# A change to a kernel

A Trainium2 kernel in raw Bass for eight cores. Each change is traced through the code before it is run; then its result is given, and at the end why.

## The inputs

From the reference program:

~~~python
D_MODEL = 2048
BATCH = 16
SEQ = 256
DEPTH = 1
DEC_BATCH = 4
DEC_SEQ = 2048
PAST_LEN = 256
GRID_W = 64
ATT_HEAD_DIM = 64
V_HEAD_DIM = 2 * ATT_HEAD_DIM
ATT_WIDTH = D_MODEL // 2
N_ATT_HEADS = ATT_WIDTH // V_HEAD_DIM
QK_WIDTH = N_ATT_HEADS * 2 * ATT_HEAD_DIM
SGU_WIDTH = D_MODEL // 2
SGU_GROUP_DIM = 128
N_SGU_GROUPS = SGU_WIDTH // SGU_GROUP_DIM
CHUNK = 128
MIX_WIDTH = ATT_WIDTH + SGU_WIDTH
IN_WIDTH = 2 * QK_WIDTH + ATT_WIDTH + 2 * SGU_WIDTH
D_FF = 4 * D_MODEL
Q_BLOCK = 128
ROPE_BASE = 10000.0
EPS = 1e-6
kernel_name = "hybrid_diffattn_sgu_dit_step"
def setup_inputs(seed: int = 0) -> dict:
    key = jax.random.key(seed)
    ks = jax.random.split(key, 24)
    f32 = jnp.float32
    nrm = lambda k, s, sc: jax.random.normal(k, s, f32) * sc
    L, D = DEPTH, D_MODEL
    return {
        "x_prompt": nrm(ks[0], (BATCH, SEQ, D), 1.0),
        "x_sample": nrm(ks[1], (DEC_BATCH, DEC_SEQ, D), 1.0),
        "cache_k": nrm(ks[2], (DEC_BATCH, L, PAST_LEN, N_ATT_HEADS, 2, ATT_HEAD_DIM), 1.0),
        "cache_v": nrm(ks[3], (DEC_BATCH, L, PAST_LEN, N_ATT_HEADS, V_HEAD_DIM), 1.0),
        "c": nrm(ks[4], (DEC_BATCH, D), 1.0),
        "c_ctx": nrm(ks[5], (D,), 1.0),
        "w_ada": nrm(ks[6], (L, D, 6 * D), 0.5 * D ** -0.5),
        "b_ada": nrm(ks[7], (L, 6 * D), 0.02),
        "norm1_w": 1.0 + nrm(ks[8], (L, D), 0.02),
        "norm2_w": 1.0 + nrm(ks[9], (L, D), 0.02),
        "w_in": nrm(ks[10], (L, D, IN_WIDTH), D ** -0.5),
        "q_norm_w": 1.0 + nrm(ks[11], (L, ATT_HEAD_DIM), 0.02),
        "k_norm_w": 1.0 + nrm(ks[12], (L, ATT_HEAD_DIM), 0.02),
        "lambda_q1": nrm(ks[13], (L, ATT_HEAD_DIM), 0.1),
        "lambda_k1": nrm(ks[14], (L, ATT_HEAD_DIM), 0.1),
        "lambda_q2": nrm(ks[15], (L, ATT_HEAD_DIM), 0.1),
        "lambda_k2": nrm(ks[16], (L, ATT_HEAD_DIM), 0.1),
        "subln_w": 1.0 + nrm(ks[17], (L, V_HEAD_DIM), 0.02),
        "sgu_norm_w": 1.0 + nrm(ks[18], (L, SGU_WIDTH), 0.02),
        "w_s": nrm(ks[19], (L, N_SGU_GROUPS, CHUNK, CHUNK), CHUNK ** -0.5),
        "b_s": 1.0 + nrm(ks[20], (L, N_SGU_GROUPS, CHUNK), 0.01),
        "w_o": nrm(ks[21], (L, MIX_WIDTH, D), MIX_WIDTH ** -0.5),
        "w_ff1": nrm(ks[22], (L, D, D_FF), D ** -0.5),
        "w_ff2": nrm(ks[23], (L, D_FF, D), D_FF ** -0.5),
    }
~~~

## The kernel

This version passes the check below. Parts that the changes do not touch are left out, as marked.

~~~python
import math
from contextlib import ExitStack
import numpy as np
import concourse.bass as bass
import concourse.mybir as mybir
from concourse.bass_utils import run_bass_kernel_spmd
F32 = mybir.dt.float32
BF16 = mybir.dt.bfloat16
AF = mybir.ActivationFunctionType
ALU = mybir.AluOpType
D = 2048
NCORES = 8
EPS = 1e-6
LAM_INIT = 0.8 - 0.6 * math.exp(-0.3 * 0)
NTOK = 1536
NALL = 2560
NKEY = 2816
HALF = 768
class _Node:
    __slots__ = ("eng", "signal", "dma")
class Sched:
    def __init__(self, nc, es):
        self.nc = nc
        self.es = es
        self.eng = {"pe": nc.tensor, "act": nc.scalar, "dve": nc.vector, "pool": nc.gpsimd, "sp": nc.sync}
        self.esem = {e: es.enter_context(nc.semaphore("c_" + e)) for e in self.eng}
        self.cnt = {e: 0 for e in self.eng}
        self.dsem = {}
        self.dcnt = {}
        self.waited = {e: {} for e in self.eng}
        self.last_w = {}
        self.readers = {}
    def _wait(self, eng, sem_name, sem, val):
        if self.waited[eng].get(sem_name, 0) >= val:
            return
        self.eng[eng].wait_ge(sem, val)
        self.waited[eng][sem_name] = val
    def add(self, eng, fn, reads=(), writes=(), key=None):
# ... lines 39 to 49 left out
        for d in deps.values():
            if d.eng == "pe" and eng == "pe" and not d.dma and key is None:
                continue
            self._wait(eng, d.signal[0], d.signal[1], d.signal[2])
        ins = fn(self.eng[eng])
        node = _Node()
        node.eng = eng
        node.dma = key is not None
        if key is not None:
            name = "d_" + str(key)
            if name not in self.dsem:
                self.dsem[name] = self.es.enter_context(self.nc.semaphore(name))
# ... lines 62 to 64 left out
            node.signal = (name, self.dsem[name], 16 * self.dcnt[name])
        else:
            self.cnt[eng] += 1
            ins.then_inc(self.esem[eng], 1)
# ... lines 69 to 75 left out
    def fence(self):
        out = []
        for f in self.eng:
            if self.cnt[f] > 0:
                nd = _Node()
                nd.eng, nd.dma, nd.signal = f, False, ("c_" + f, self.esem[f], self.cnt[f])
                out.append(nd)
        for name, sem in self.dsem.items():
            nd = _Node()
            nd.eng, nd.dma, nd.signal = "sp", True, (name, sem, 16 * self.dcnt[name])
            out.append(nd)
        return out
    def nodes(self, keys):
        out = {}
        for k in keys:
            w = self.last_w.get(k)
            if w is not None:
                out[id(w)] = w
            for nd in self.readers.get(k, ()):
                out[id(nd)] = nd
        return list(out.values())
    def seed(self, keys, nodes):
        for k in keys:
            self.readers[k] = list(nodes)
    def barrier(self, engines=("pe", "act", "dve", "pool", "sp")):
        for e in engines:
            for f in self.eng:
                if self.cnt[f] > 0:
                    self._wait(e, "c_" + f, self.esem[f], self.cnt[f])
            for name, sem in self.dsem.items():
                self._wait(e, name, sem, 16 * self.dcnt[name])
        self.last_w = {}
        self.readers = {}
class Bump:
    def __init__(self, t, off, end):
        self.t, self.off, self.end = t, off, end
    def take(self, n, dt=BF16):
        w = n * (2 if dt == F32 else 1)
        assert self.off + w <= self.end, (self.off, w, self.end)
        ap = self.t[:, self.off:self.off + w]
        self.off += w
        return ap.bitcast(F32) if dt == F32 else ap
class Ring:
    def __init__(self, name, tiles):
        self.name = name
        self.tiles = tiles
        self.i = 0
    def next(self):
        j = self.i % len(self.tiles)
        self.i += 1
        return self.tiles[j], (self.name, j)
def build_program():
    nc = bass.Bass("TRN2", target_bir_lowering=False)
    def din(name, shape):
        return nc.dram_tensor(name, list(shape), F32, kind="ExternalInput").ap()
    def dout(name, shape):
        return nc.dram_tensor(name, list(shape), F32, kind="ExternalOutput").ap()
# ... lines 133 to 143 left out
    gsc = nc.dram_tensor("gate_rows", [4, D], F32)
    def flat(t):
        return t.rearrange("p k n -> p (k n)")
    def xrows(tt):
        if tt < 4:
            return xp[tt * 128:(tt + 1) * 128, :]
        return xs[(tt - 4) * 128:(tt - 3) * 128, :]
    def yrows(tt):
        if tt < 4:
            return yp[tt * 128:(tt + 1) * 128, :]
        return ys[(tt - 4) * 128:(tt - 3) * 128, :]
# ... lines 155 to 157 left out
def _body(nc, top, L):
    globals().update({k: v for k, v in L.items() if k not in ("nc", "top")})
    with top:
        S = Sched(nc, top)
        A = S.add
        def sbt(es, name, shape, dt=F32):
            return es.enter_context(nc.sbuf_tensor(name, list(shape), dt))
        def pst(es, name, shape, dt=F32):
            return es.enter_context(nc.psum_tensor(name, list(shape), dt))
# ... lines 167 to 175 left out
        def p6_next():
            j = p6_i[0] % 6
            p6_i[0] += 1
            return p6_tiles[j], p6_names[j]
# ... lines 180 to 190 left out
        def sguT_ap(g, c0, n):
            return shr[:, g * NTOK + c0:g * NTOK + c0 + n]
# ... lines 193 to 206 left out
        with ExitStack() as p0:
# ... lines 208 to 229 left out
            A("act", lambda e: e.activation(out=scT[:].rearrange("p k r -> p (k r)"), in_=cT_t[:], func=AF.Silu), reads=["cT_t"], writes=["scT"])
            for blk in range(8):
                wt, wr = wa.next()
                A("pool", lambda e, wt=wt, blk=blk: e.dma_start(out=flat(wt[:]), in_=w_adaA[blk, :, :]), writes=[wr], key=wr)
                pt, pr = pg.next()
                def mm(e, wt=wt, pt=pt):
                    for kc in range(16):
                        ins = e.matmul(pt[0:2, :], lhsT=scT[:, kc, :], rhs=wt[:, kc, :], start=(kc == 0), stop=(kc == 15))
                    return ins
                A("pe", mm, reads=[wr, "scT"], writes=[pr])
                A("dve", lambda e, pt=pt, blk=blk: e.tensor_tensor(out=mod[0:2, blk * 512:(blk + 1) * 512], in0=pt[0:2, :],
                                                                    in1=mod[0:2, blk * 512:(blk + 1) * 512], op=ALU.add),
                  reads=[pr, ("mod", blk)], writes=[("mod", blk)])
            for ci, (chunk, dst) in enumerate([(0, S1), (1, A1)]):
                pt, pr = pg.next()
                def tr(e, pt=pt, chunk=chunk):
                    for kc in range(16):
                        c0 = chunk * D + kc * 128
                        ins = e.transpose(pt[:, kc * 2:kc * 2 + 2], mod[0:2, c0:c0 + 128], identf[0:2, 0:2])
                    return ins
# ... lines 250 to 256 left out
        MODC = [("modc", i) for i in range(2)]
        def norm_stats(src_ap, src_res, xn_ring):
            sa, sar = st_a.next()
            xn, xnr = xn_ring.next()
            A("act", lambda e: e.activation(out=xn[:], in_=src_ap, func=AF.Square, accum_out=sa[:, 0:1]), reads=[src_res], writes=[xnr, sar])
            A("act", lambda e: e.activation(out=sa[:, 1:2], in_=sa[:, 0:1], func=AF.Sqrt, bias=epsc[:, 0:1], scale=1.0 / D),
              reads=[sar, "epsc"], writes=[sar])
            A("dve", lambda e: e.reciprocal(out=sa[:, 2:3], in_=sa[:, 1:2]), reads=[sar], writes=[sar])
            A("dve", lambda e: e.tensor_scalar(out=xn[:], in0=src_ap, scalar1=sa[:, 2:3], scalar2=None, op0=ALU.mult),
              reads=[src_res, sar], writes=[xnr])
            return xn, xnr
        def norm_tr(xn, xnr, Acol, Scol, r, dst, dst_res, col0):
            for q in range(2):
                pt, pr = pT.next()
                def tr(e, pt=pt, q=q):
                    for j in range(8):
                        kc = q * 8 + j
                        ins = e.transpose(pt[:, j * 128:(j + 1) * 128], xn[:, kc * 128:(kc + 1) * 128], identb[:])
                    return ins
                A("pe", tr, reads=[xnr, "identb"], writes=[pr])
                for j in range(8):
                    kc = q * 8 + j
                    if q == 0:
                        A("act", lambda e, pt=pt, j=j, kc=kc: e.activation(out=dst(kc, col0, 128), in_=pt[:, j * 128:(j + 1) * 128], func=AF.Identity,
                                                                          bias=Scol[:, kc, r:r + 1], scale=Acol[:, kc, r:r + 1]),
                          reads=[pr] + MODC, writes=[(dst_res, kc)])
                    else:
                        A("dve", lambda e, pt=pt, j=j, kc=kc: e.tensor_scalar(out=dst(kc, col0, 128), in0=pt[:, j * 128:(j + 1) * 128],
                                                                             scalar1=Acol[:, kc, r:r + 1], scalar2=Scol[:, kc, r:r + 1],
                                                                             op0=ALU.mult, op1=ALU.add),
                          reads=[pr] + MODC, writes=[(dst_res, kc)])
        with ExitStack() as pf:
            hT_own = sbt(pf, "hT_own", [128, 16, NTOK], BF16)
            def hTs(kc, c0, n):
                if c0 < NTOK:
                    return hT_own[:, kc, c0:c0 + n]
                return shr[:, kc * 1024 + (c0 - NTOK):kc * 1024 + (c0 - NTOK) + n]
            with ExitStack() as pn:
# ... lines 295 to 297 left out
                for tt in range(20):
# ... lines 299 to 301 left out
                    if prev is not None:
                        norm_tr(prev[0], prev[1], A1, S1, 0 if prev[2] < 4 else 1, hTs, ("hT", prev[2]), prev[2] * 128)
                    prev = cur
                norm_tr(prev[0], prev[1], A1, S1, 1, hTs, ("hT", prev[2]), prev[2] * 128)
                S.barrier()
            ARENA = 50700
            arena = sbt(pf, "arena", [128, ARENA], BF16)
            if True:
                ar = Bump(arena, 0, ARENA)
                def tk3(a_, b_, dt=BF16):
                    return ar.take(a_ * b_, dt).rearrange("p (a b) -> p a b", b=b_)
                wsm = Ring("wsm", [tk3(16, 128) for i in range(5)])
                W_END = ar.off
# ... lines 315 to 338 left out
                def pj_next():
                    j = pj_i[0] % 3
                    pj_i[0] += 1
                    return pj_tiles[j], pj_names[j]
                class Posts:
                    def __init__(self):
                        self.t = 0
                        self.q = []
                        self.n = 0
                    def post(self, delay, fn):
                        self.q.append((self.t + delay, self.n, fn))
                        self.n += 1
                    def tick(self):
                        self.t += 1
                        while True:
                            due = [x for x in self.q if x[0] <= self.t]
                            if not due:
                                return
                            x = min(due)
                            self.q.remove(x)
                            x[2]()
                    def flush(self):
                        while self.q:
                            self.tick()
                FP = Posts()
                MP = Posts()
                pm_held = [None]
                def pm_free():
                    fn, pm_held[0] = pm_held[0], None
                    if fn is not None:
                        fn()
                def pm_use(emit, consume):
                    pm_free()
                    emit()
                    pm_held[0] = consume
                    FP.post(2, lambda: pm_free() if pm_held[0] is consume else None)
                wslab = {}
                def w_dma(h, kind):
                    wt, wr = wsm.next()
                    row = {"q": 0, "k": 8, "v": 16}[kind] + h
                    A("pool", lambda e: e.dma_start(out=flat(wt[:]), in_=w_in[row, :, :]), writes=[wr], key=wr)
                    wslab[(h, kind)] = (wt, wr)
                def c_dma(h):
                    kt, kr = ckb.next()
                    A("pool", lambda e: e.dma_start(out=kt[:], in_=ck[:, h * 128:(h + 1) * 128].rearrange("(t p) n -> p t n", p=128)), writes=[kr], key=kr)
                    wslab[(h, "c")] = (kt, kr)
                ada_slots = {}
                ada_i = [0]
                def ada_dma(k):
                    wt, wr = wa2.next()
                    A("pool", lambda e: e.dma_start(out=flat(wt[:]), in_=w_adaB[k, :, :]), writes=[wr], key=wr)
                    ada_slots[k] = (wt, wr)
                def ada_unit():
                    k = ada_i[0]
                    if k >= 64:
                        return
                    ada_i[0] += 1
                    ci, j = k // 16, k % 16
                    wt, wr = ada_slots.pop(k)
                    if ci < 2:
                        dst = S2 if ci == 0 else A2
                        def mm(e):
                            for kc in range(16):
                                ins = e.matmul(pm[:, 0:2], lhsT=wt[:, kc, :], rhs=scT[:, kc, :], start=(kc == 0), stop=(kc == 15))
                            return ins
                        pm_use(lambda: A("pe", mm, reads=[wr, "scT"], writes=[pmr]),
                               lambda: A("dve", lambda e: e.tensor_tensor(out=dst[:, j, :], in0=pm[:, 0:2], in1=badaT_t[:, ci * 32 + 2 * j:ci * 32 + 2 * j + 2], op=ALU.add),
                                         reads=[pmr, "badaT_t"], writes=[("modc2", ci, j)]))
                        if k == 31:
                            def fin():
                                for r in range(2):
                                    A("dve", lambda e, r=r: e.scalar_tensor_tensor(out=A2[:, :, r], in0=A2[:, :, r], scalar=1.0, in1=nw2_t[:], op0=ALU.add, op1=ALU.mult),
                                      reads=[("modc2", 1, jj) for jj in range(16)] + ["nw2_t"], writes=[("modc2", 1, jj) for jj in range(16)])
                            FP.post(4, fin)
                    else:
                        gi = ci - 2
                        mt, mr = mch.next()
                        A("sp", lambda e: e.dma_start(out=mt[:], in_=badaG[gi, :, j * 128:(j + 1) * 128]), writes=[mr], key=mr)
                        def mm(e):
                            for kc in range(16):
                                ins = e.matmul(pm[0:2, 0:128], lhsT=scT[:, kc, :], rhs=wt[:, kc, :], start=(kc == 0), stop=(kc == 15))
                            return ins
                        def fin():
                            A("dve", lambda e: e.tensor_tensor(out=mt[:], in0=pm[0:2, 0:128], in1=mt[:], op=ALU.add), reads=[pmr, mr], writes=[mr])
                            A("sp", lambda e: e.dma_start(out=gsc[2 * gi:2 * gi + 2, j * 128:(j + 1) * 128], in_=mt[:]), reads=[mr], writes=[("gsc", gi, j)], key=("gsc", k % 2))
                        pm_use(lambda: A("pe", mm, reads=[wr, "scT"], writes=[pmr]), fin)
                    if k + 3 < 64:
                        FP.post(4, lambda: ada_dma(k + 3))
                def blk_chain(h, kind, tb, pt, pr):
                    p = h % 2
                    wcol = 0 if kind == "q" else 1
                    c0 = tb * 512
                    st = {}
                    def c1():
                        sq, sqr = tb_ring.next()
                        A("act", lambda e: e.activation(out=sq[:], in_=pt[:], func=AF.Square), reads=[pr], writes=[sqr])
                        st["sq"] = (sq, sqr)
                    def c2():
                        sq, sqr = st["sq"]
                        pm_use(lambda: A("pe", lambda e: e.matmul(pm[:], lhsT=bones[:], rhs=sq[:], start=True, stop=True), reads=[sqr, "bones"], writes=[pmr]), c3)
                    def c3():
                        rs, rsr = tf.next()
                        A("act", lambda e: e.activation(out=rs[:], in_=pm[:], func=AF.Ln, bias=epsc[:, 0:1], scale=1.0), reads=[pmr, "epsc"], writes=[rsr])
                        A("act", lambda e: e.activation(out=rs[:], in_=rs[:], func=AF.Exp, scale=-0.5), reads=[rsr], writes=[rsr])
                        st["rs"] = (rs, rsr)
                    def c4():
                        rs, rsr = st["rs"]
                        zt, zr = tf.next() if tb == 0 else tb_ring.next()
                        A("dve", lambda e: e.scalar_tensor_tensor(out=zt[:], in0=pt[:], scalar=qkw_t[:, wcol:wcol + 1], in1=rs[:], op0=ALU.mult, op1=ALU.mult),
                          reads=[pr, rsr, "qkw"], writes=[zr])
                        st["z"] = (zt, zr)
                    def c5():
                        zt, zr = st["z"]
                        if tb == 0:
                            if kind == "q":
                                A("act", lambda e: e.activation(out=qz[p][:, 0:512], in_=zt[:], func=AF.Copy), reads=[zr], writes=[("q", p, 0)])
                            else:
                                A("dve", lambda e: e.tensor_copy(out=kT[p][:, 0:512], in_=zt[:]), reads=[zr], writes=[("kT", p, 0)])
                                def tr(e):
                                    for j in range(4):
                                        ins = e.transpose(pm[:, j * 128:(j + 1) * 128], zt[:, j * 128:(j + 1) * 128], identf[:])
                                    return ins
# ... lines 461 to 467 left out
                    def c7():
                        so, sor = tf.next()
                        A("act", lambda e: e.activation(out=so[:], in_=pm[:], func=AF.Copy), reads=[pmr], writes=[sor])
                        A("sp", lambda e: e.dma_start(out=sk[:, h * 128:(h + 1) * 128].rearrange("(t p) n -> p t n", p=128), in_=so[:].rearrange("p (t n) -> p t n", n=128)),
                          reads=[sor], key=sor)
                    def c6():
                        if tb == 0:
                            return
                        t1, t1r = st["t1"]
                        t2, t2r = tf.next()
                        r0 = (tb - 1) * 512
                        A("dve", lambda e: e.tensor_tensor(out=t2[:], in0=pt[:], in1=sinT[:, r0:r0 + 512], op=ALU.mult), reads=[pr, "sinT"], writes=[t2r])
                        if kind == "k":
                            A("dve", lambda e: e.tensor_tensor(out=kT[p][:, c0:c0 + 512], in0=t1[:], in1=t2[:], op=ALU.add), reads=[t1r, t2r], writes=[("kT", p, tb)])
                        else:
                            A("dve", lambda e: e.tensor_tensor(out=qz[p][:, c0:c0 + 512], in0=t1[:], in1=t2[:], op=ALU.add), reads=[t1r, t2r], writes=[("q", p, tb)])
                    for d, fn in ((1, c1), (3, c2), (7, c4), (9, c5), (11, c6)):
                        FP.post(d, fn)
                def fill(h):
                    p = h % 2
                    def tick():
                        FP.tick()
                    def blk(kind, tb):
                        wt, wr = wslab[(h, kind)]
                        pt, pr = pj_next()
                        for u in range(8):
                            tick()
                            def mm(e, u=u):
                                for kc in range(2 * u, 2 * u + 2):
                                    ins = e.matmul(pt[:], lhsT=wt[:, kc, :], rhs=hTs(kc, tb * 512, 512), start=(kc == 0), stop=(kc == 15))
                                return ins
                            A("pe", mm, reads=[wr] + [("hT", tb * 4 + j) for j in range(4)], writes=[pr])
                            if u == 7:
                                blk_chain(h, kind, tb, pt, pr)
                            yield
                    def vgrp(tb):
                        wt, wr = wslab[(h, "v")]
                        pt, pr = pj_next()
                        for u2 in range(8):
                            tick()
                            u, k0 = u2 // 2, (u2 % 2) * 8
                            def mm(e, u=u, k0=k0):
                                for kc in range(k0, k0 + 8):
                                    ins = e.matmul(pt[:, u * 128:(u + 1) * 128], lhsT=hTs(kc, tb * 512 + u * 128, 128), rhs=wt[:, kc, :], start=(kc == 0), stop=(kc == 15))
                                return ins
                            A("pe", mm, reads=[wr] + [("hT", tb * 4 + u)], writes=[pr])
                            if u2 == 7:
                                def ev():
                                    A("act", lambda e: e.activation(out=vv[p][:, tb * 4:tb * 4 + 4, 0:128], in_=pt[:].rearrange("p (t n) -> p t n", n=128), func=AF.Copy),
                                      reads=[pr], writes=[("vv", p, tb)])
                                    if tb == 0:
                                        so, sor = tf.next()
                                        A("act", lambda e: e.activation(out=so[:], in_=pt[:], func=AF.Copy), reads=[pr], writes=[sor])
                                        A("sp", lambda e: e.dma_start(out=sv[:, h * 128:(h + 1) * 128].rearrange("(t p) n -> p t n", p=128), in_=so[:].rearrange("p (t n) -> p t n", n=128)),
                                          reads=[sor], key=sor)
                                FP.post(2, ev)
                            yield
                    def cache():
                        tick()
                        kt, kr = wslab[(h, "c")]
                        def tr(e):
                            for j in range(2):
                                ins = e.transpose(pmb[:, j * 128:(j + 1) * 128], kt[:, j, :], identb[:])
                            return ins
                        pm_use(lambda: A("pe", tr, reads=[kr, "identb"], writes=[pmr]),
                               lambda: A("dve", lambda e: e.tensor_copy(out=kT[p][:, NALL:NKEY], in_=pmb[:, 0:256]), reads=[pmr], writes=[("kT", p, 5)]))
                        yield
                    def ada(n):
                        if h == 0:
                            return
                        for _ in range(n):
                            tick()
                            ada_unit()
                            yield
                    A("pool", lambda e: e.dma_start(out=vv[p][:, 20:22, 0:128], in_=cv[:, h * 128:(h + 1) * 128].rearrange("(t p) n -> p t n", p=128)),
                      writes=[("vv", p, 5)], key=("cvv", p))
                    yield from blk("k", 1)
                    yield from ada(1)
                    yield from vgrp(1)
                    yield from blk("k", 2)
                    if h + 1 < 8:
                        w_dma(h + 1, "k")
                        w_dma(h + 1, "q")
                        c_dma(h + 1)
                    yield from ada(1)
                    yield from vgrp(2)
                    yield from blk("q", 1)
                    yield from ada(1)
                    yield from cache()
                    yield from vgrp(0)
                    yield from blk("k", 0)
                    yield from ada(1)
                    yield from blk("q", 2)
                    yield from ada(1)
                    yield from vgrp(3)
                    yield from blk("k", 3)
                    yield from ada(1)
                    yield from vgrp(4)
                    yield from blk("k", 4)
                    if h + 1 < 8:
                        FP.post(6, lambda: w_dma(h + 1, "v"))
                    yield from ada(1)
                    yield from blk("q", 0)
                    yield from ada(1)
                    FP.flush()
                FILL_UNITS = 8 * 13 + 1 + 8
                LATK = list(range(4, 22))
                BLOCKS = [(512, LATK), (768, LATK), (0, [0, 1]), (1024, LATK), (256, [2, 3]), (1280, LATK)]
                steps = [(h, q0, keys[2 * ki], ki, len(keys) // 2) for h in range(8) for (q0, keys) in BLOCKS for ki in range(len(keys) // 2)]
                fills = {h: fill(h) for h in range(8)}
                filled = [0] * 9
                def pull(h):
                    if h >= 8 or filled[h] < 0:
                        return False
                    try:
                        next(fills[h])
                        filled[h] += 1
                        return True
                    except StopIteration:
                        filled[h] = -1
                        return False
                def drain(h):
                    while pull(h):
                        pass
                s_of = {}
                def s_mm(si):
                    if si >= len(steps):
                        return
                    h, q0, kt, ki, n = steps[si]
                    if filled[h] >= 0:
                        drain(h)
                    p = h % 2
                    if h == 7 and si % 2 == 1:
                        bk, bkr = [pg.tiles[0], pg.tiles[1]], [("pg", 0), ("pg", 1)]
                    else:
                        bk, bkr = [pS.tiles[0], pS.tiles[1]], [("pS", 0), ("pS", 1)]
                    def fn(e):
                        for j in range(2):
                            for c in range(2):
                                ins = e.matmul(bk[c][:, j * 256:j * 256 + 256], lhsT=kT[p][64 * c:64 * c + 64, (kt + j) * 128:(kt + j) * 128 + 128],
                                               rhs=qz[p][64 * c:64 * c + 64, q0:q0 + 256], start=True, stop=True)
                        return ins
                    A("pe", fn, reads=[("kT", p, (kt + j) // 4) for j in range(2)] + [("q", p, q0 // 512)], writes=bkr)
                    s_of[si] = (bk, bkr)
                pO_res = [("pO", 0), ("pO", 1)]
                fin_i = [0]
                fin_busy = [False, False]
                def finish(h, q0):
                    z = fin_i[0] % 2
                    fin_i[0] += 1
                    if fin_busy[z]:
                        MP.flush()
                    fin_busy[z] = True
                    sb_, sbr = st_b.next()
                    sc_, scr = st_a.next()
                    orw, a0_t, o_t, on_t = o_raw[z], a0_b[z], o_b[z], on_b[z]
                    for b in range(2):
                        A("dve", lambda e, b=b: e.tensor_copy(out=orw[:, 2 * b:2 * b + 2, 0:129], in_=pO[b][:, 0:260].rearrange("p (a b) -> p a b", b=130)[:, :, 0:129]),
                          reads=[pO_res[b]], writes=[("oraw", z, b)])
                    ORAW = [("oraw", z, b) for b in range(2)]
                    def f1():
                        A("dve", lambda e: e.reciprocal(out=sb_[:, 0:4], in_=orw[:, :, 128]), reads=ORAW, writes=[sbr])
                        odd = sb_[:, 0:4].rearrange("p (a b) -> p a b", b=2)[:, :, 1]
                        A("dve", lambda e: e.tensor_scalar(out=odd, in0=odd, scalar1=neglam[:, 0:1], scalar2=None, op0=ALU.mult),
                          reads=[sbr, "neglam"], writes=[sbr])
                    def f2():
                        for b in range(2):
                            A("dve", lambda e, b=b: e.tensor_scalar(out=a0_t[:, b, :], in0=orw[:, 2 * b, 0:128], scalar1=sb_[:, 2 * b:2 * b + 1], scalar2=None, op0=ALU.mult),
                              reads=ORAW + [sbr], writes=[("a0", z, b)])
                        for b in range(2):
                            A("dve", lambda e, b=b: e.scalar_tensor_tensor(out=o_t[:, b, :], in0=orw[:, 2 * b + 1, 0:128], scalar=sb_[:, 2 * b + 1:2 * b + 2], in1=a0_t[:, b, :],
                                                                           op0=ALU.mult, op1=ALU.add),
                              reads=ORAW + [sbr, ("a0", z, b)], writes=[("o_t", z, b)])
                    def f3():
                        A("dve", lambda e: e.tensor_tensor(out=a0_t, in0=o_t, in1=o_t, op=ALU.mult),
                          reads=[("o_t", z, b) for b in range(2)], writes=[("a0", z, b) for b in range(2)])
                        A("dve", lambda e: e.reduce_sum(out=sc_[:, 0:2], in_=a0_t, axis=mybir.AxisListType.X), reads=[("a0", z, b) for b in range(2)], writes=[scr])
                    def f4():
                        A("act", lambda e: e.activation(out=sc_[:, 4:6], in_=sc_[:, 0:2], func=AF.Ln, bias=epsc[:, 0:1], scale=1.0 / 128), reads=[scr, "epsc"], writes=[scr])
                        A("act", lambda e: e.activation(out=sc_[:, 4:6], in_=sc_[:, 4:6], func=AF.Exp, scale=-0.5), reads=[scr], writes=[scr])
                    def f5():
                        for b in range(2):
                            A("dve", lambda e, b=b: e.scalar_tensor_tensor(out=on_t[:, b, :], in0=o_t[:, b, :], scalar=sc_[:, 4 + b:5 + b], in1=subw[:], op0=ALU.mult, op1=ALU.mult),
                              reads=[("o_t", z, b), scr, "subw"], writes=[("on_t", z, b)])
                    def f6():
                        def tr(e):
                            for b in range(2):
                                ins = e.transpose(pmb[:, b * 128:(b + 1) * 128], on_t[:, b, :], identb[:])
                            return ins
                        A("pe", tr, reads=[("on_t", z, b) for b in range(2)] + ["identb"], writes=[pmr])
                    def f7():
                        A("dve", lambda e: e.tensor_copy(out=attT[:, h, q0:q0 + 256], in_=pmb[:, 0:256]), reads=[pmr], writes=[("attT", h, q0)])
                    def f8():
                        fin_busy[z] = False
                        pm_use(f6, f7)
                    for d, fn in ((1, f1), (2, f2), (3, f3), (5, f4), (8, f5), (11, f8)):
                        MP.post(d, fn)
                for kd in ("k", "q", "v"):
                    w_dma(0, kd)
                c_dma(0)
                for k in range(3):
                    ada_dma(k)
                drain(0)
                s_mm(0)
                NS = len(steps) // 8
                for si, (h, q0, kt, ki, n) in enumerate(steps):
                    p = h % 2
                    MP.tick()
                    bk, bkr = s_of.pop(si)
                    Ps = []
                    for c in range(2):
                        P, Pr = PT_ring.next()
                        A("act", lambda e, t=bk[c], P=P: e.activation(out=P, in_=t[:], func=AF.Exp, scale=0.125), reads=[bkr[c]], writes=[Pr])
                        Ps.append((P, Pr))
                    want = ((si % NS) + 1) * FILL_UNITS // (NS - 2)
                    if h + 1 < 8:
                        want = max(want, filled[h + 1] + 1)
                    while h + 1 < 8 and 0 <= filled[h + 1] < want:
                        if not pull(h + 1):
                            break
                    if h == 7:
                        FP.tick()
                        if si % 4 == 2:
                            ada_unit()
                    s_mm(si + 1)
                    MP.tick()
                    for b in range(2):
                        def av(e, Ps=Ps, b=b, kt=kt, ki=ki, p=p, n=n):
                            for j in range(2):
                                for c in range(2):
                                    ins = e.matmul(pO[b][:, c * 130:c * 130 + 129], lhsT=Ps[c][0][:, j * 256 + b * 128:j * 256 + b * 128 + 128], rhs=vv[p][:, kt + j, 0:129],
                                                   start=(ki == 0 and c == 0 and j == 0), stop=(ki == n - 1 and j == 1), skip_group_check=True)
                            return ins
                        A("pe", av, reads=[Ps[0][1], Ps[1][1], ("vones", p)] + [("vv", p, (kt + j) // 4) for j in range(2)], writes=[pO_res[b]])
                    if ki == n - 1:
                        finish(h, q0)
                MP.flush()
                FP.flush()
                while ada_i[0] < 64:
                    ada_unit()
                    FP.flush()
            MODC2 = [("modc2", ci, j) for ci in range(2) for j in range(16)]
            f1 = S.fence()
            tl = Bump(arena, W_END, ARENA)
            wbt = [tl.take(4096) for _ in range(2)]
            R2 = tl.off
            wg = [tl.take(4096) for _ in range(4)]
            gg_ring = Ring("gg", [tl.take(1024, F32) for _ in range(2)])
            gn_ring = Ring("gn", [tl.take(1024) for _ in range(3)])
            sgw = tl.take(1024, F32)
            wsb = tl.take(1024)
            bsb = tl.take(1024, F32)
            mt_ring = Ring("mt", [tl.take(512, F32) for _ in range(3)])
            S.seed([("wg", i) for i in range(4)] + [("gg", i) for i in range(2)] + [("gn", i) for i in range(3)] + ["sgw", "wsb", "bsb"]
                   + [("mt", i) for i in range(3)] + [("wb", 0), ("wb", 1)], f1)
            wb = Ring("wb", [wbt[0], wbt[1], shr[:, 12288:16384]])
            def wcol(wt, kc, c0, n):
                return wt[:, kc * 256 + c0:kc * 256 + c0 + n]
            pend_w = []
            def w_load(src):
                wt, wr = wb.next()
                A("pool", lambda e: e.dma_start(out=wt, in_=src), writes=[wr], key=wr)
                pend_w.append((wt, wr))
            w_order = []
            for half in range(2):
                w_order += [w_o[nb, :, :] for nb in range(8)]
                for rd in range(4):
                    w_order += [w_ff1[rd * 8 + fb, :, :] for fb in range(8)] + [w_ff2[rd * 8 + nb, :, :] for nb in range(8)]
            w_pos = [0]
            def w_more():
                if w_pos[0] < len(w_order):
                    w_load(w_order[w_pos[0]])
                    w_pos[0] += 1
# ... lines 741 to 743 left out
            def u_dma(gi):
                wt, wr = wsm.next()
                A("pool", lambda e: e.dma_start(out=flat(wt), in_=w_in[24 + gi, :, :]), writes=[wr], key=wr)
                return wt, wr
# ... lines 748 to 753 left out
            for gi in range(8):
# ... lines 755 to 757 left out
                    def mm(e, pt=pt, wu=wu, tb=tb):
                        for kc in range(16):
                            ins = e.matmul(pt[:], lhsT=wu[:, kc, :], rhs=hTs(kc, tb * 512, 512), start=(kc == 0), stop=(kc == 15))
                        return ins
# ... lines 762 to 764 left out
                if gi + 5 < 8:
                    us.append(u_dma(gi + 5))
            f2 = S.nodes([("wsm", i) for i in range(5)])
            gt = Bump(arena, 0, W_END)
            gates = [gt.take(2048) for _ in range(4)]
            S.seed([("gates", i) for i in range(4)], f2)
            for _ in range(3):
                w_more()
# ... lines 773 to 782 left out
                    def mm(e, pt=pt, nb=nb):
                        for kc in range(16):
                            ins = e.matmul(pt[:], lhsT=hTs(kc, tt * 128, 128), rhs=wgv[:, 2 * nb:2 * nb + 2, kc, :], start=(kc == 0), stop=(kc == 15))
                        return ins
# ... lines 787 to 790 left out
                def post():
                    A("dve", lambda e: e.tensor_tensor(out=sa[:, 3:4], in0=sa[:, 0:1], in1=sa[:, 1:2], op=ALU.add), reads=[sar], writes=[sar])
                    A("dve", lambda e: e.tensor_scalar(out=sa[:, 3:4], in0=sa[:, 3:4], scalar1=1.0 / 1024, scalar2=None, op0=ALU.mult), reads=[sar], writes=[sar])
                    A("dve", lambda e: e.tensor_tensor(out=sa[:, 4:5], in0=sa[:, 3:4], in1=sa[:, 3:4], op=ALU.mult), reads=[sar], writes=[sar])
                    A("dve", lambda e: e.scalar_tensor_tensor(out=sa[:, 5:6], in0=sa[:, 2:3], scalar=1.0 / 1024, in1=sa[:, 4:5], op0=ALU.mult, op1=ALU.subtract),
                      reads=[sar], writes=[sar])
                    A("act", lambda e: e.activation(out=sa[:, 6:7], in_=sa[:, 5:6], func=AF.Sqrt, bias=epsc[:, 0:1], scale=1.0), reads=[sar, "epsc"], writes=[sar])
                    A("dve", lambda e: e.reciprocal(out=sa[:, 6:7], in_=sa[:, 6:7]), reads=[sar], writes=[sar])
                    A("dve", lambda e: e.tensor_scalar(out=gg, in0=gg, scalar1=sa[:, 3:4], scalar2=sa[:, 6:7], op0=ALU.subtract, op1=ALU.mult), reads=[ggr, sar], writes=[ggr])
                    A("dve", lambda e: e.tensor_tensor(out=gn, in0=gg, in1=sgw, op=ALU.mult), reads=[ggr, "sgw"], writes=[gnr])
# ... lines 801 to 803 left out
                        def mx(e, pm_=pm_, q=q):
                            for j in range(4):
                                g = q * 4 + j
                                ins = e.matmul(pm_[:, j * 128:(j + 1) * 128], lhsT=gn[:, g * 128:(g + 1) * 128], rhs=wsb[:, g * 128:(g + 1) * 128], start=True, stop=True)
                            return ins
# ... lines 809 to 835 left out
            def ytile(half, nb):
                c = slice(nb * 256, nb * 256 + 256)
                if half == 0:
                    return [(yp[:, c], 0, 4), (ys[0:256, c], 4, 2)]
                return [(ys[256:1024, c], 0, 6)]
            def xtile(nb):
                return xs[256:1024, nb * 256:nb * 256 + 256]
            def rows(ap):
                return ap.rearrange("(t p) n -> p t n", p=128)
# ... lines 845 to 849 left out
            def fused_add(pt, pr, ti, nb, gi, r):
                tmp, tmr = tmp_ring.next()
                c = slice(nb * 256, nb * 256 + 256)
                A("dve", lambda e: e.tensor_tensor(out=tmp, in0=pt[:, 0:256], in1=gates[gi * 2 + r][:, c], op=ALU.mult), reads=[pr, ("gates", gi * 2 + r)], writes=[tmr])
                A("dve", lambda e: e.tensor_tensor(out=acc[:, ti, c], in0=acc[:, ti, c], in1=tmp, op=ALU.add), reads=[tmr, ("acc", ti, nb)], writes=[("acc", ti, nb)])
            for half in range(2):
                t0 = half * 6
                for nb in range(8):
                    wt, wr = pend_w.pop(0)
                    for ti in range(6):
                        tt = t0 + ti
                        r = 0 if tt < 4 else 1
                        pt, pr = p6_next()
                        def mm(e, pt=pt, wt=wt, tt=tt):
                            for kc in range(16):
                                lt = attT[:, kc, tt * 128:(tt + 1) * 128] if kc < 8 else sguT_ap(kc - 8, tt * 128, 128)
                                ins = e.matmul(pt[:, 0:256], lhsT=lt, rhs=wcol(wt, kc, 0, 256), start=(kc == 0), stop=(kc == 15))
                            return ins
                        A("pe", mm, reads=[wr] + [("sguT", q, tt) for q in range(2)] + [("attT", h_, q_) for h_ in range(8) for q_ in range(0, NTOK, 256)], writes=[pr])
                        if late_mix and ti in (1, 3):
                            late_mix.pop(0)[1]()
                        fused_add(pt, pr, ti, nb, 0, r)
# ... lines 872 to 878 left out
                def norm_a(ti):
                    sa, sar = st_a.next()
                    xn, xnr = xn2_ring.next()
                    A("dve", lambda e: e.reduce_sum(out=sa[:, 0:1], in_=ssp[:, ti * 8:ti * 8 + 8], axis=mybir.AxisListType.X), reads=[("ssp", ti, nb) for nb in range(8)], writes=[sar])
                    A("act", lambda e: e.activation(out=sa[:, 1:2], in_=sa[:, 0:1], func=AF.Sqrt, bias=epsc[:, 0:1], scale=1.0 / D), reads=[sar, "epsc"], writes=[sar])
                    A("dve", lambda e: e.reciprocal(out=sa[:, 2:3], in_=sa[:, 1:2]), reads=[sar], writes=[sar])
                    A("dve", lambda e: e.tensor_scalar(out=xn, in0=acc[:, ti, :], scalar1=sa[:, 2:3], scalar2=None, op0=ALU.mult),
                      reads=[sar] + [("acc", ti, nb) for nb in range(8)], writes=[xnr])
                    return xn, xnr
                def norm_b(ti, xn, xnr):
                    for q in range(2):
                        pt, pr = pT.next()
                        def tr(e, pt=pt, q=q):
                            for j in range(8):
                                kc = q * 8 + j
                                ins = e.transpose(pt[:, j * 128:(j + 1) * 128], xn[:, kc * 128:(kc + 1) * 128], identb[:])
                            return ins
                        A("pe", tr, reads=[xnr, "identb"], writes=[pr])
                        dst = h2T[:, q * 8:q * 8 + 8, ti * 128:(ti + 1) * 128]
                        src = pt.rearrange("p (k t) -> p k t", t=128)
                        wk = [("h2T", k_, 0 if ti < 4 else 1) for k_ in range(q * 8, q * 8 + 8)]
                        if q == 0:
                            A("act", lambda e, dst=dst, src=src: e.activation(out=dst, in_=src, func=AF.Copy), reads=[pr], writes=wk)
                        else:
                            A("dve", lambda e, dst=dst, src=src: e.tensor_copy(out=dst, in_=src), reads=[pr], writes=wk)
                def modulate(b_):
                    c0, cn = (0, 512) if b_ == 0 else (512, 256)
                    r = 0 if (half == 0 and b_ == 0) else 1
                    for kc in range(16):
                        ap = h2T[:, kc, c0:c0 + cn]
                        if kc % 4 == 3:
                            A("act", lambda e, ap=ap, kc=kc: e.activation(out=ap, in_=ap, func=AF.Identity, bias=S2[:, kc, r:r + 1], scale=A2[:, kc, r:r + 1]),
                              reads=[("h2T", kc, b_)] + MODC2, writes=[("h2T", kc, b_)])
                        else:
                            A("dve", lambda e, ap=ap, kc=kc: e.tensor_scalar(out=ap, in0=ap, scalar1=A2[:, kc, r:r + 1], scalar2=S2[:, kc, r:r + 1], op0=ALU.mult, op1=ALU.add),
                              reads=[("h2T", kc, b_)] + MODC2, writes=[("h2T", kc, b_)])
# ... lines 915 to 924 left out
                for rd in range(4):
                    for fb in range(8):
                        wt, wr = pend_w.pop(0)
                        for (fj, c0, cn) in ((0, 0, 512), (1, 0, 512), (0, 512, 256), (1, 512, 256)):
                            fc = fb * 2 + fj
                            pt, pr = p6_next()
                            def mm(e, pt=pt, wt=wt, fj=fj, c0=c0, cn=cn):
                                for kc in range(16):
                                    ins = e.matmul(pt[:, 0:cn], lhsT=wcol(wt, kc, fj * 128, 128), rhs=h2T[:, kc, c0:c0 + cn], start=(kc == 0), stop=(kc == 15))
                                return ins
                            A("pe", mm, reads=[wr] + [("h2T", kc, 0 if c0 == 0 else 1) for kc in range(16)], writes=[pr])
                            rl, rlr = rl_ring.next()
                            A("act", lambda e, pt=pt, rl=rl, cn=cn: e.activation(out=rl[:, 0:cn], in_=pt[:, 0:cn], func=AF.Relu), reads=[pr], writes=[rlr])
# ... lines 938 to 940 left out
                    for nb in range(8):
                        wt, wr = pend_w.pop(0)
                        for ti in range(6):
                            tt = t0 + ti
                            r = 0 if tt < 4 else 1
                            pt, pr = p6_next()
                            def mm(e, pt=pt, wt=wt, ti=ti):
                                for fc in range(16):
                                    ins = e.matmul(pt[:, 0:256], lhsT=aT[:, fc, ti * 128:(ti + 1) * 128], rhs=wcol(wt, fc, 0, 256), start=(fc == 0), stop=(fc == 15))
                                return ins
                            A("pe", mm, reads=[wr] + [("aT", fc, 0 if ti < 4 else 512) for fc in range(16)], writes=[pr])
                            fused_add(pt, pr, ti, nb, 1, r)
                        w_more()
# ... lines 954 to 962 left out
def _rope_tables(order):
    n_freq = 16
    freqs = (10000.0 ** (-np.arange(n_freq, dtype=np.float32) / n_freq)).astype(np.float32)
    r = (order // 64).astype(np.float32)
    col = (order % 64).astype(np.float32)
    ang_r = r[:, None] * freqs
    ang_c = col[:, None] * freqs
    ang = np.concatenate([ang_r, ang_r, ang_c, ang_c], axis=-1)
    cos = np.cos(ang).astype(np.float32).T
    sin = np.sin(ang).astype(np.float32).T
    return np.ascontiguousarray(np.concatenate([cos, cos], 0)), np.ascontiguousarray(np.concatenate([sin, sin], 0))
def _consts():
    ident = np.eye(128, dtype=np.float32)
    bones = np.zeros((128, 128), np.float32)
    bones[0:64, 0:64] = 1.0 / 64
    bones[64:128, 64:128] = 1.0 / 64
    perm = np.zeros((128, 128), np.float32)
    for d in range(128):
        if d % 32 < 16:
            perm[d + 16, d] = -1.0
        else:
            perm[d - 16, d] = 1.0
    return ident, bones, perm
_NC_CACHE = {}
def kernel(x_prompt, x_sample, cache_k, cache_v, c, c_ctx, w_ada, b_ada, norm1_w, norm2_w, w_in,
# ... lines 988 to 993 left out
    def slabs(w, n):
        k, c = w.shape
        return np.ascontiguousarray(w.reshape(16, 128, c // n, n).transpose(2, 1, 0, 3).reshape(c // n, 128, 16 * n))
    wa_, wi_, w2_, ba_ = f(w_ada)[0], f(w_in)[0], f(w_ff2)[0], f(b_ada)[0]
    shared = {
# ... lines 999 to 1002 left out
        "qkw": np.ascontiguousarray(np.stack([np.tile(f(q_norm_w)[0], 2), np.tile(f(k_norm_w)[0], 2)], axis=1)),
# ... lines 1004 to 1046 left out
~~~

## The check

Each version is built for the chip and then run in the instruction-level simulator with its race detector on. The run must end, and the outputs must be finite and agree with the reference within bounds. A version can fail by a data race, a semaphore race, a deadlock, NaN or inf, wrong values, a read of memory that it has not written, or a refusal by the build. The simulator fills memory that was never written with NaN and refuses most reads of bytes that still belong to an earlier tile.

## Change 1, to the kernel above

~~~diff
--- before.py
+++ after.py
@@ -554,9 +554,6 @@
                     yield from blk("q", 1)
                     yield from ada(1)
                     yield from cache()
-                    yield from vgrp(0)
-                    yield from blk("k", 0)
-                    yield from ada(1)
                     yield from blk("q", 2)
                     yield from ada(1)
                     yield from vgrp(3)
@@ -564,12 +561,14 @@
                     yield from ada(1)
                     yield from vgrp(4)
                     yield from blk("k", 4)
+                    yield from ada(1)
+                    yield from vgrp(0)
+                    yield from blk("k", 0)
                     if h + 1 < 8:
                         FP.post(6, lambda: w_dma(h + 1, "v"))
                     yield from ada(1)
                     yield from blk("q", 0)
                     yield from ada(1)
-                    FP.flush()
                 FILL_UNITS = 8 * 13 + 1 + 8
                 LATK = list(range(4, 22))
                 BLOCKS = [(512, LATK), (768, LATK), (0, [0, 1]), (1024, LATK), (256, [2, 3]), (1280, LATK)]
@@ -660,7 +659,7 @@
                     def f8():
                         fin_busy[z] = False
                         pm_use(f6, f7)
-                    for d, fn in ((1, f1), (2, f2), (3, f3), (5, f4), (8, f5), (11, f8)):
+                    for d, fn in zip((1, 2, 3, 5, 8, 11) if q0 >= 512 else (4, 6, 8, 10, 13, 16), (f1, f2, f3, f4, f5, f8)):
                         MP.post(d, fn)
                 for kd in ("k", "q", "v"):
                     w_dma(0, kd)
@@ -679,7 +678,7 @@
                         P, Pr = PT_ring.next()
                         A("act", lambda e, t=bk[c], P=P: e.activation(out=P, in_=t[:], func=AF.Exp, scale=0.125), reads=[bkr[c]], writes=[Pr])
                         Ps.append((P, Pr))
-                    want = ((si % NS) + 1) * FILL_UNITS // (NS - 2)
+                    want = ((si % NS) + 1) * FILL_UNITS // NS
                     if h + 1 < 8:
                         want = max(want, filled[h + 1] + 1)
                     while h + 1 < 8 and 0 <= filled[h + 1] < want:
~~~

### Trace

1. Hunks in order.
   - `vgrp(0)`, `blk("k", 0)` and one `ada(1)` move from after `cache()` to after `blk("k", 4)`. This touches `wsm` slots, `pj` banks, `kT`, `vv`, `sk` and `sv`.
   - The closing `FP.flush()` of `fill` goes. This touches the pending `c1..c6` closures of the last block.
   - `finish` delays become 4, 6, 8, 10, 13, 16 for `q0 < 512`.
   - `want` divides by `NS` instead of `NS - 2`.

2. Unit count. There are k 5, q 3 and v 5 blocks, so 13 × 8 = 104, plus cache 1. The `ada(1)` calls now follow k1, k2, q1, q2, k3, k4, k0 and q0, which is 8. The total is 113 = `FILL_UNITS`, unchanged.

3. Does the moved `vgrp(0)` lose its weight slab? Head 0 holds k, q, v in `wsm` 0, 1, 2. After `blk("k", 2)`, head 1 takes 3 and 4. The post of `w_dma(h + 1, "v")` comes after k0, so slot 0 (k of head 0) is loaded after its last matmul is emitted. Slots 1 and 2 are refilled after k2 of fill(1), past every head-0 read. The 6-tick post fires within the 8 ticks of q0. This closes.

4. Are k0 and v0 emitted before their readers? `kT` tb 0 and `vv` tb 0 are read from local step 18 (9 + 9 latent steps first). k0's `c5` is due 9 ticks after its last unit, and `ada(1)` plus q0 give 9 (8 for head 0, the rest from the next fill). These precede step 18.

5. Finish delays. MP ticks twice per step. Finishes occur at local steps 8, 17, 18, 27, 28 and 37. The one at 18 uses z = 0 and is done 16 ticks later, near step 26; the next z = 0 is at 28. The one at 28 ends near 36. `fin_busy` forces a flush otherwise. No buffer is reused early.

6. Without the flush, does the q0 chain reach `qz` before `s_mm` reads ("q", p, 0)? The chain is posted at the last unit of q0, tick T, with `c1` at T+1, `c2` at T+3, `c4` at T+7 and `c5` at T+9. For heads 0 to 6 the next fill pulls about three units per step, so it completes within a few steps. For head 7 one tick per step reaches T+9 well before local step 18. The order for `qz` holds.

7. Does `pt` survive until `c4`? For heads 0 to 6 the `pj` ring of 3 reuses a bank only after two further blocks, at least 17 ticks later, past T+7. That closes.

8. Head 7 has another writer. `if h == 7 and si % 2 == 1` takes `pg.tiles[0]` and `pg.tiles[1]` for scores. Eight 2 KiB banks exist per partition. `pS` takes 2, `pO` 2 and `pm` 1, leaving 3 for `pj_tiles`, whose definition is not printed. The pg tiles hold scores beside live `pS`, `pO` and `pm`, so they must be two of those three. The last q0 is block number 8 × 13 − 1 = 103, and 103 % 3 = 1. `pj_tiles[1]` is a pg bank in either natural listing.

9. Timing at the end of head 6. At local step 36, `want` = 37 × 113 // 38 = 110. At step 37 it is 113. Pull 112 issues the last q0 matmuls and posts the chain at T; pull 113 ticks to T+1, running only `c1`. `s_mm(266)` then calls `drain(7)`, which meets StopIteration and formerly would have come after a flush. Step 266 is even and uses `pS`.

10. In loop step 266 (head 7, local 0), `FP.tick()` reaches T+2. `s_mm(267)` follows at once; 267 is odd, so PE writes scores with `start=True` over all 512 columns of both pg banks. `c4` runs at T+7, in step 271, and reads `in0=pt[:]`. By then scores of 267, 269 and 271 have been written (`s_mm(271)` is emitted in step 270). The projection of q for head 7, tokens 0 to 511, is gone.

11. Is that seen as a race? If `pj_names` carries the pg keys, the score matmul waits on `c1`, and `c4` waits on the score matmul. Every access is ordered, only with the wrong contents. Nothing is unwritten or non-finite. The lost q is normalised with the right `rs` but holds scores, so head 7's attention for all four prompt tiles is wrong. Its output is then renormalised by f3 to f5, giving an order-one error in one of 16 groups of the mix.

12. Weighing: steps 3 to 7 close. Steps 8 to 11 give a deterministic overwrite before `c4`, depending only on the unprinted order of `pj_tiles`. The forecast is finite but wrong prompt outputs.

Verdict before the run: it gives wrong values (chance of passing: 10 in 100).

### Result

The version failed with a data race.

~~~text
PsumBankConflict: PSUM bank conflict (core 0): DVE READ(pg1) and the earlier Activation READ(pg1) both use PSUM bank 1, partitions 0-31, and nothing orders them: the earlier instruction is Activation instruction #1086 and engine DVE is only synchronized with Activation instructions through #1082.
Prior Instruction I-14478 : ACT Activation out=[dt.bfloat16@arena_set+43736:[[50700, 128], [1, 512]]] in=[dt.float32@pg1_set:[[512, 128], [1, 512]], 0, 0.125, 0] func=ActivationFunctionType.Exp  update:S[c_act]++1
Current Instruction I-14481 : DVE TensorScalarPtr out=[dt.float32@arena_set+19564:[[25350, 128], [1, 512]]] in=[dt.float32@pg1_set:[[512, 128], [1, 512]], dt.float32@qkw_t_set:[[2, 128], [1, 1]], dt.float32@arena_set+19052:[[25350, 128], [1, 512]]] op0=AluOpType.mult reverse0=False op1=AluOpType.mult reverse1=False apply_transpose=False is_tensor_scalar_addr=False is_scalar_tensor_tensor=True is_tensor_tensor_scan=False negate_second_output=False  update:S[c_dve]++1
~~~

## Trying a fix

Steps 9 to 11 found the overwrite; only step 11's "no race" fails: the DVE `c4` read of `pg1` (I-14481) meets the scores' Exp read (Activation #1086), DVE being synchronized through #1082. A repair must emit head 7's chain before `s_mm(267)`, so its `fill` flushes.

~~~diff
--- before.py
+++ after.py
@@ -570,4 +570,6 @@
                     yield from blk("q", 0)
                     yield from ada(1)
+                    if h == 7:
+                        FP.flush()
                 FILL_UNITS = 8 * 13 + 1 + 8
                 LATK = list(range(4, 22))
~~~

`drain(7)` inside `s_mm(266)` resumes the generator past its last yield, so `c1` to `c5` are emitted before the odd score matmul of step 267 takes `pg1`. Heads 0 to 6 still roll their chains into the next fill, which never shares its banks with scores. The risk left is a `tf` or `tb_ring` tile reused too early in the new block order, whose ring sizes are not printed; block spacing inside a fill is unchanged, so this weighs little. Chance of passing: 88 in 100.

The patched version passed the check.

The run confirms that a flush for head 7 alone removes the conflict. It cures the fault and gives up only head 7's late chain; no chip ran it. "must" is too strong: `c4` is the last reader, so that much suffices, and a flush under the main loop's `if h == 7:` at local step 0 would serve. Step 11 has no "no race"; it says "Every access is ordered". Block spacing inside a fill is not unchanged either: for heads 1 to 7, q2 now ends 10 ticks after q1, where the next chain, that of k0, ended 18 ticks after it. The run passed, but the unprinted ring sizes cannot be checked from the code shown. Hunks were not run singly.

## Why change 1 failed

The rule is in the message and in the Trainium skill's PSUM page: two engines on one bank and quadrant collide, reads included. On hardware, reads that overlap in time raise the collision error and can return wrong data; `c4` in any case finds q overwritten. Before the change, `want` reached 113 at local step 35 of head 6, and step 264 ran the flush, ahead of every head-7 score.

The trace in hindsight. Step 11 went wrong: "Every access is ordered, only with the wrong contents." It assumed that an order against the score matmul also orders `c4` against that matmul's other reader. It did not pair `A("act", ... func=AF.Exp, scale=0.125), reads=[bkr[c]]` with `c4`'s `reads=[pr, rsr, "qkw"]`. The ACT result that `c4` waits for, `rs`, comes from step 269, while the Exp of step 271 is emitted just before the tick that runs `c4`. That was visible in the main loop, and the PSUM page names ScalarE-read with VectorE-read as a collision.

Steps 9 and 10 had the real overlap and the right steps, though step 9's "formerly" is loose: in the old code fill(7) was already exhausted, flush included, at step 264, so `s_mm(266)` did not call `drain(7)`. Step 8's bank is borne out by the message. The overwrite that they forecast is a second consequence of the same overlap. No run shows its values. The patched version does not have it, since the flush emits `c4` before the scores of step 267.

To carry over. When a flush of delayed work is removed, find where each late closure lands and list every other engine's access to its PSUM bank at that point. Check read against read too, because two readers that each wait for the same earlier writer are not thereby ordered against each other.
